# A change to a kernel

A Trainium2 kernel in raw Bass. Each change is traced through the code before it is run; then its result is given, and at the end why.

## The inputs

From the reference program:

~~~python
D_MODEL = 1024
BATCH = 1
SEQ = 512
DEPTH = 2
N_MIXERS = 2
N_GLA_LAYERS = (DEPTH + 1) // 2
N_SWA_LAYERS = DEPTH // 2
GLA_HEADS = 4
GLA_DK = D_MODEL // 2
GLA_DV = D_MODEL
GLA_HK = GLA_DK // GLA_HEADS
GLA_HV = GLA_DV // GLA_HEADS
GLA_GATE_RANK = 16
GLA_GATE_NORMALIZER = 16.0
GLA_CHUNK = 64
GLA_IN = 2 * GLA_DK + 2 * GLA_DV + GLA_GATE_RANK
SWA_HEAD_DIM = 64
SWA_Q_HEADS = D_MODEL // SWA_HEAD_DIM
SWA_GROUP = 8
SWA_KV_HEADS = SWA_Q_HEADS // SWA_GROUP
SWA_WINDOW = 128
SWA_BLOCK = SWA_WINDOW
SWA_IN = (SWA_Q_HEADS + 2 * SWA_KV_HEADS) * SWA_HEAD_DIM
D_FF = 4 * D_MODEL
NORM_EPS = 1e-6
POOL_WINDOWS = (2, 4, 8, 16)
POOL_GROUP = D_MODEL // 8
POOL_WIDTH = POOL_GROUP * len(POOL_WINDOWS)
SSM_D_INNER = D_MODEL
SSM_HEAD_DIM = 64
SSM_HEADS = SSM_D_INNER // SSM_HEAD_DIM
SSM_GROUPS = 2
SSM_STATE = 128
SSM_CONV = 4
SSM_CHUNK = 128
SSM_CONV_DIM = SSM_D_INNER + 2 * SSM_GROUPS * SSM_STATE
EVEN_IN = POOL_WIDTH + SSM_D_INNER + SSM_CONV_DIM + SSM_HEADS
def setup_inputs(seed=0):
    out = dict(first_inputs(seed))
    for name, value in second_inputs(seed + 1).items():
        if name != "x":
            out[name + "_2"] = value
    return out
def setup_inputs(seed=0):
    import zlib
    import numpy as np
    out = dict(_drawn_inputs(seed))
    spreads = {}
    factors = {'gla_b_gate_up': 8.0,
     'swa_sinks': 7.274,
     'pool_scale_2': 3.714,
     'conv_b_2': 8.0,
     'd_skip_2': 8.0,
     'ssm_norm_w_2': 4.522,
     'q_norm_w_2': 8.0,
     'kv_norm_w_2': 5.023,
     'fgate_b_2': 29.944}
    for name, (base, spread) in spreads.items():
        noise = np.random.default_rng([zlib.crc32(name.encode()), seed]).standard_normal(out[name].shape)
        drawn = base * np.exp(spread * noise) if base else spread * noise
        out[name] = __import__('jax').numpy.asarray(drawn.astype(out[name].dtype))
    for name, factor in factors.items():
        out[name] = (out[name] * factor).astype(out[name].dtype)
    return out
~~~

## The kernel

This version passes the check below. Parts that the changes do not touch are left out, as marked.

~~~python
import itertools
from contextlib import ExitStack
from dataclasses import dataclass
import numpy as np
import concourse.bass as bass
from concourse import mybir
F32 = mybir.dt.float32
F32R = mybir.dt.float32r
U32 = mybir.dt.uint32
BF16 = mybir.dt.bfloat16
ALU = mybir.AluOpType
ACT = mybir.ActivationFunctionType
AX = mybir.AxisListType.X
P = 128
# ... lines 15 to 30 left out
def shape_constants():
# ... lines 32 to 42 left out
    bands = np.zeros((P, 4, 16), np.float32)
    for g, w in enumerate((2, 4, 8, 16)):
        bands[:, g, :] = w / np.minimum(np.arange(16) + 1, w)
# ... lines 46 to 55 left out
    return k, bands.reshape(P, 64), rope
class Sig:
    def __init__(self, sem):
        self.sem, self.n, self.at = sem, 0, {}
    def tick(self, *key, by=1):
        self.n += by
        if key:
            self.at[key] = self.n
        return by
# ... lines 65 to 69 left out
    def wait_ge(self, sig, *key):
        value = sig.n if not key else sig.at[key] if self.counted else sig.at.get(key, 0)
        if self.passed.get(sig, 0) < value:
            self.passed[sig] = value
            self.e.wait_ge(sig.sem, value)
# ... lines 75 to 80 left out
def program(nc, d, out):
    with ExitStack() as ctx:
# ... lines 83 to 108 left out
        X = sb("X", [P, NT, D])
# ... lines 110 to 153 left out
        FFN_LAST = [(fHH[k // 2][:, k % 2, :], fHL[k // 2][:, k % 2, :]) for k in range(6)]
        take = region("g_", s_off, s_end)
        gQX = take("QX", [P, 4, NT, 192])
        gK = take("K", [P, 4, T])
        gKXF = take("KX", [P, 4 * NT * 192])
        gKX = gKXF[:, :].rearrange("p (h t c) -> p h t c", h=4, t=NT)
        gLN = gKXF[:, 0:NT * T].rearrange("p (t n) -> p t n", t=NT)
        gLA = take("LA", [P, NT, T])
        gKE = gLA[:, :, :].rearrange("p t (h a) -> p t h a", h=4)
        gG = take("G", [P, NT, D])
        gS = take("S", [P, 4, 256])
        gAT = take("AT", [P, 2, 4, P])
        gRK = take("RK", [P, T], F32R)
        gWG = take("WG", [P, T], F32R)
        gBL = take("BL", [P, 3, 4, 8])
        take = region("s_", s_off, s_end)
        sQ = take("Q", [P, 16, T], F32R)
        sKH = take("KH", [P, 2, T], F32R)
        sKL = take("KL", [P, 2, T], F32R)
        sV = take("V", [P, NT, P])
        sS = take("S", [P, 6, 512])
        sPT = take("PT", [P, 4, 512])
        take = region("e_", s_off, s_end)
        eXS = take("XS", [P, NT, D])
        eBC = take("BC", [P, 4, T])
        eBT = take("BT", [P, NT, 256])
        eCV = take("CV", [P, 4, T])
        eCB = take("CB", [P, 2, NT, P])
        ePH = take("PH", [P, 4, T], F32R)
        ePL = take("PL", [P, 4, T], F32R)
        eBAND = take("BAND", [P, 12, P])
        ePW = take("PW", [P, 4, P])
        eDT = take("DT", [P, 10, 64])
        eAT = take("AT", [48, T])
        eAR = take("AR", [96, T], F32R)
        take = region("eg_", gb_off, gb_end)
        eACC0 = take("ACC0", [P, NT, T])
        eDF = take("DF", [P, 2, T])
        eMEAN = eACC0[:, :, :]
        eSUM = [TB[:, :, :].rearrange("p a n -> p (a n)")[:, 528 * j:528 * j + 528] for j in range(3)]
        eFIRST = eBAND[:, 0, 0:64].rearrange("p (g n) -> p g n", g=4)
        eACC1 = TB[:, :, :].rearrange("p a (b n) -> p (a b) n", b=2)
        eST = JUNK[:, :].rearrange("p (g n) -> p g n", g=2)
        eL = at("e_L", ah_off, [P, 3, NT, P])
        eM = at("e_M", ah_off + 3 * NT * P * 4, [P, 3, NT, P])
        eXE = eBAND[:, :, :].rearrange("p (t a) n -> p t (a n)", t=3)
        eTM = at("e_TM", al_off, [P, 2, T])
        take = region("o_", s_off, s_end)
        oQ = take("Q", [P, 4, T])
        oK = take("K", [P, 4, T])
        oV = take("V", [P, NT, T])
        oMQ = take("MQ", [96, 8, T])
        oMV = take("MV", [P, NT, T])
        oROPE = take("ROPE", [P, 2 * T + P])
        oF = take("F", [P, 4, 32])
        oPT2 = take("PT2", [P, 2, 512])
        oQT = at("o_QT", ah_off + 6 * T * 4, [P, 2, T])
        oQR = at("o_QR", al_off + 6 * T * 4, [P, 2, T])
        oMK = at("o_MK", y_off, [96, 8, T])
        oFR = at("o_FR", tb_off + (D + T) * 4, [96, T], F32R)
        take = region("og_", gb_off, gb_end)
        oS = take("S", [P, 4, 512])
        oPT = take("PT", [P, 2, 512])
        mm = Sig(ctx.enter_context(nc.semaphore("matmul_done")))
        sc = Sig(ctx.enter_context(nc.semaphore("scalar_done")))
        ve = Sig(ctx.enter_context(nc.semaphore("vector_done")))
        po = Sig(ctx.enter_context(nc.semaphore("pool_done")))
        hi = Sig(ctx.enter_context(nc.semaphore("weight_hi_rounded")))
        lo = Sig(ctx.enter_context(nc.semaphore("weight_lo_rest")))
        raw = [[Sig(ctx.enter_context(nc.semaphore(f"raw_landed{b}{k}"))) for k in range(4)] for b in range(4)]
        landed = [Sig(ctx.enter_context(nc.semaphore(f"weight_landed{i}"))) for i in range(NS)]
        ld = {n: Sig(ctx.enter_context(nc.semaphore("ld_" + n))) for n in (
            "x0", "x1", "x2", "x3", "ident", "vecs", "const", "rows", "gate_up", "gains0", "gains1", "bands",
            "ln_mix0", "ln_ffn0", "rope", "key_rope", "ln_mix1", "ln_ffn1")}
        stored = Sig(ctx.enter_context(nc.semaphore("stored")))
        sigs = [mm, sc, ve, po, hi, lo, stored, *landed, *ld.values(), *itertools.chain(*raw)]
        BA, BB = [0, 1, 2, 3], [4, 5, 6, 7]
        AHL = [(AH[:, k, :], AL[:, k, :]) for k in range(8)]
        stream = []
        beside = set()
        first = {}
        mixed = {}
        raw_at = {}
        def cols(w, c0, n):
            return lambda kc: [(0, n, w[kc * P:(kc + 1) * P, c0:c0 + n])]
        def row(ap, n):
            return ap.rearrange("(o n) -> o n", o=1).broadcast_to((P, n))
        def vcol(c):
            return VC[:, c:c + 1]
        def stc(k, t):
            return ST[:, 96 + 4 * k + t:97 + 4 * k + t]
        def y_tile(t, kc):
            return Y[:, t, kc * P:(kc + 1) * P]
        def x_tile(t, kc):
            return X[:, t, kc * P:(kc + 1) * P]
        def g_tile(t, kc):
            return gG[:, t, kc * P:(kc + 1) * P]
        def width(i):
            return max(c + n for c, n, *_ in stream[i])
        def load(e, name, *pieces):
            for o, i in pieces:
                e.dma_start(o, i).then_inc(ld[name].sem, ld[name].tick(0, by=16))
        def blocks(ap):
            return ap.rearrange("p (k c) -> p k c", k=8)
        def weight_in(e, w, i):
            if i >= len(stream):
                return
            if i >= NS:
                w.wait_ge(lo, i - NS)
            for D, c, b, k in raw_at.get(i, ()):
                raw_in(e, w, D, c, b, k)
            if i in mixed:
                return
            s = i % NS
            for c, n, ap, *inner in stream[i]:
                dst = WS[:, s, c:c + n]
                if inner:
                    dst = blocks(dst)[:, :, inner[0]:inner[0] + ap.shape[2]]
                elif len(ap.shape) == 3:
                    dst = dst.rearrange("p (a b) -> p a b", a=ap.shape[1])
                e.dma_start(dst, ap).then_inc(landed[s].sem, landed[s].tick(i, by=16))
        def weight_hi(e, w, i):
            if i >= len(stream):
                return
            n, s = width(i), i % NS
            if i >= NS:
                w.wait_ge(mm, "used", i - NS)
            if i in mixed:
                source, *at = mixed[i]
                w.wait_ge(*at)
                e.activation(WH[:, s, 0:n], source, ACT.Copy).then_inc(hi.sem, hi.tick(i))
                return
            w.wait_ge(landed[s], i)
            e.activation(WH[:, s, 0:n], WS[:, s, 0:n], ACT.Copy).then_inc(hi.sem, hi.tick(i))
        def weight_lo(e, w, i):
            if i >= len(stream):
                return
            n, s = width(i), i % NS
            w.wait_ge(hi, i)
            if i in beside:
                e.tensor_tensor(blocks(WH[:, s, 0:384])[:, :, 32:48], blocks(WS[:, s, 0:384])[:, :, 32:48],
                                blocks(WH[:, s, 0:384].bitcast(F32))[:, :, 32:48], ALU.subtract).then_inc(lo.sem, lo.tick(i))
                return
            source = mixed[i][0] if i in mixed else WS[:, s, 0:n]
            e.tensor_tensor(WL[:, s, 0:n], source, WH[:, s, 0:n].bitcast(F32), ALU.subtract).then_inc(lo.sem, lo.tick(i))
# ... lines 299 to 423 left out
        def narrow(e, w, name, src, b, xs, ready, held):
            if name not in first:
                first[name] = i = len(stream)
                rows = src[:, :].rearrange("(k p) c -> p k c", p=P)
                stream.append([(0, 384, rows[:, :, 3072:3088], 0), (0, 384, rows[:, :, 3056:3088], 16),
# ... lines 429 to 456 left out
        def act_feat(e, w, name, half, banks, gain, free, js=range(4)):
            hs = slice(256 * half, 256 * half + 256)
            for j in js:
# ... lines 460 to 467 left out
                else:
                    w.wait_ge(ve, "vecs")
# ... lines 470 to 492 left out
        def act_sumsq(e, w, name, t):
            w.wait_ge(sc)
            e.activation(JUNK[:, :], X[:, t, :], ACT.Square, accum_out=stc(5, t)).then_inc(sc.sem, sc.tick("sq", name, t))
# ... lines 496 to 503 left out
        def dve_norm_out(e, w, name, t):
            w.wait_ge(po, "rstd", name, t)
            for z in range(2) if t == 3 else [0]:
                c = slice(512 * z, 512 * z + 512) if t == 3 else slice(0, D)
                e.tensor_scalar(Y[:, t, c], X[:, t, c], stc(7, t), None, ALU.mult).then_inc(
# ... lines 509 to 568 left out
        def dve_add(e, w, name, t, by_halves=False):
            w.wait_ge(po, "prstd", name, t)
            w.wait_ge(ve, "put", name, t, 1)
            for z in range(2) if by_halves else [0]:
                c = slice(512 * z, 512 * z + 512) if by_halves else slice(0, D)
                e.scalar_tensor_tensor(X[:, t, c], Y[:, t, c], stc(4, t), X[:, t, c], ALU.mult, ALU.add).then_inc(
# ... lines 575 to 682 left out
        def dve_ln_put(e, w, name, t, cg, b, scale):
            o = X[:, t, cg * 512:(cg + 1) * 512]
# ... lines 685 to 697 left out
        def dve_ln_centre(e, w, name, t, g, gtok):
            w.wait_ge(ve, "var", name, t)
            w.wait_ge(*gtok)
            e.scalar_tensor_tensor(X[:, t, :], X[:, t, :], ST[:, 64 + 2 * t:65 + 2 * t], g, ALU.subtract,
                                   ALU.mult).then_inc(ve.sem, ve.tick("centred", name, t))
        def dve_ln_out(e, w, name, t, b_):
            w.wait_ge(po, "rstd", name, t)
            w.wait_ge(ve, "centred", name, t)
            e.scalar_tensor_tensor(X[:, t, :], X[:, t, :], ST[:, 76 + t:77 + t], b_, ALU.mult, ALU.add).then_inc(
# ... lines 707 to 712 left out
        def dve_ln_last(e, w, name, b0, b1, g, b_, gtok):
# ... lines 714 to 727 left out
            e.scalar_tensor_tensor(X[:, 1, 0:512], X[:, 1, 0:512], ST[:, 77:78], b_[:, 0:512], ALU.mult, ALU.add).then_inc(
# ... lines 729 to 732 left out
            for z in range(2):
                e.scalar_tensor_tensor(X[:, 2, halves[z]], X[:, 2, halves[z]], ST[:, 68:69], g[:, halves[z]], ALU.subtract,
# ... lines 735 to 746 left out
            for i in (0, 1):
# ... lines 748 to 750 left out
                e.scalar_tensor_tensor(X[:, 3, c], p, ST[:, 79:80], b_[:, c], ALU.mult, ALU.add).then_inc(
                    ve.sem, ve.tick("x", name, 3, i))
        def dve_ln_sum(e, w, name, i, part):
            c, p = part
            w.wait_ge(ve, "part", name, 3, 1 if i else 0)
            e.scalar_tensor_tensor(p, X[:, 3, c], 1.0, p, ALU.mult, ALU.add).then_inc(ve.sem, ve.tick("put", name, 3, i))
# ... lines 757 to 783 left out
        def act_ln_close(e, w, name, nk, b1, free, last=False, b0=None):
# ... lines 785 to 794 left out
            else:
                run(late)
                for t, z in ((0, 0), (0, 1), (1, 1), (2, 0), (2, 1)):
# ... lines 798 to 800 left out
                    e.activation(X[:, t, c], X[:, t, c], ACT.Copy, scale=ST[:, 76 + t:77 + t]).then_inc(
# ... lines 802 to 805 left out
                e.activation(X[:, 3, c], p, ACT.Copy, scale=ST[:, 79:80]).then_inc(sc.sem, sc.tick("scaled", name, 3, 2))
# ... lines 807 to 810 left out
        def pool_ln_last(e, w, name, nk, b_):
            run(weight_steps(weight_lo, e, w, name + ".0", nk))
            run(weight_steps(weight_lo, e, w, name + ".1", nk))
            def add(t, z, c):
                w.wait_ge(sc, "scaled", name, t, z)
                e.tensor_tensor(X[:, t, c], X[:, t, c], b_[:, c], ALU.add).then_inc(po.sem, po.tick("x", name, t, z))
# ... lines 817 to 871 left out
        def raw_in(e, w, D, c, b, k):
# ... lines 873 to 878 left out
            e.dma_start(raw_tile(b, k), D.w[r:r + P, n:n + 512]).then_inc(raw[b][k].sem, raw[b][k].tick(D.name, c, by=16))
# ... lines 880 to 1180 left out
        FFN = [Down(f"ffn{j}", d["ffn_w_down_2"][j], hF, fOH, fOL, 2, "gated", (mm, "feat", ("ev.out", "odd.out")[j], 1, 3),
                    X, ALPHA) for j in range(2)]
# ... lines 1183 to 1305 left out
        def g_slot_free(h, k):
# ... lines 1307 to 1311 left out
            return (ve, "vecs")
        def pe_gla(e, w, held):
            def first_half():
                w.wait_ge(ld["ident"], 0)
                w.wait_ge(ld["vecs"], 0)
                e.transpose(PS[BB[0]][:, 0:NV], TB[0:NV, 0, 0:P], CK[0:NV, C_ID:C_ID + NV]).then_inc(
                    mm.sem, mm.tick("vecs"))
                held[BB[0]] = (ve, "vecs")
# ... lines 1320 to 1339 left out
            def gate_in(t):
# ... lines 1341 to 1343 left out
                w.wait_ge(ve, "gate_up")
# ... lines 1345 to 1354 left out
            def decays(h):
# ... lines 1356 to 1358 left out
                w.wait_ge(ld["const"], 0)
# ... lines 1360 to 1372 left out
                for h in range(4):
                    q = e.transpose(PS[b][:, h * P:(h + 1) * P], gK[:, h, t * P:(t + 1) * P], IDENT)
                q.then_inc(mm.sem, mm.tick("kend", t))
                held[b] = (ve, "kendt", t)
            for kc in gemm(e, w, "gla.v1", "T", cols(gw, 1536, 512), 8, AHL, gB, feats("n0"), held):
                if kc in END_STEP:
                    end_keys(END_STEP[kc])
            for t in range(NT):
                held[gB[t]] = (sc, "v", t, 1)
            def scores(t):
                b = gB[0]
                w.wait_ge(*held[b])
                w.wait_ge(po, "qdec", 3)
                w.wait_ge(ve, "kdec", 3)
                for h in range(4):
                    for z in range(2):
                        q = e.matmul(PS[b][:, h * P + 64 * z:h * P + 64 * z + 64], gKX[:, h, t, 64 * z:64 * z + P],
                                     gQX[:, h, t, 128 * z:128 * z + 64], start=True, stop=True)
                q.then_inc(mm.sem, mm.tick("att", t))
                held[b] = (ve, "att", t)
            def state(t):
                for h in range(4):
                    b = gB[1 + h // 2]
                    if h % 2 == 0:
                        w.wait_ge(*held[b])
                        w.wait_ge(ve, "kendt", t)
                        w.wait_ge(sc, "v", 3, 1)
                    q = e.matmul(PS[b][:, (h % 2) * 256:(h % 2) * 256 + 256], gKE[:, t, h, :],
                                 Y[:, t, h * 256:(h + 1) * 256], start=True, stop=True)
                    if h % 2 == 1:
                        q.then_inc(mm.sem, mm.tick("state", t, h // 2))
                        held[b] = (ve, "state", t, h)
            def outputs(t):
                k = t % 2
                for h in range(4):
                    b, oc = gOUT[h], slice((h % 2) * 256, (h % 2) * 256 + 256)
                    if h % 2 == 0:
                        w.wait_ge(*held[b])
                    w.wait_ge(ve, "att", t)
                    q = e.matmul(PS[b][:, oc], gAT[:, k, h, :], Y[:, t, h * 256:(h + 1) * 256], start=True, stop=t == 0,
                                 skip_group_check=True)
                    if t:
                        w.wait_ge(ve, "state", t - 1, 3)
                        q = e.matmul(PS[b][:, oc], gQX[:, h, t, 0:P], gS[:, h, :], start=False, stop=True,
                                     skip_group_check=True)
                    q.then_inc(mm.sem, mm.tick("gout", t))
                    held[b] = (ve, "normed", t, h)
            for kc in gemm(e, w, "gla.g0", "T", cols(gw, 2048, 512), 8, AHL, gA, feats("n0"), held, tail=1):
                if kc in (0, 4):
                    scores(kc // 4)
                    state(kc // 4)
                elif kc in (1, 5):
                    outputs(kc // 4)
            for t in range(NT):
                held[gA[t]] = (sc, "gate", t, 0)
            for kc in gemm(e, w, "gla.g1", "T", cols(gw, 2560, 512), 8, AHL, gA, feats("n0"), held, tail=2):
                if kc in (0, 4):
                    scores(2 + kc // 4)
                    if kc == 0:
                        state(2)
                elif kc in (1, 5):
                    outputs(2 + kc // 4)
            for t in range(NT):
                held[gA[t]] = (sc, "gate", t, 1)
            def gated(t):
                return (ve, "gated", t)
            def second_gated():
                pe_feat(e, w, "gla.o", g_tile, gated, 1, gD, held)
            pe_feat(e, w, "gla.o", g_tile, gated, 0, gD, held)
            pe_rms_close(e, w, "gla.out", lambda cg: cols(d["gla_w_out"][0], cg * 512, 512), 8, AHL, feats("gla.o"),
# ... lines 1443 to 1448 stand in the diff
            load(e, "vecs", (TB[0:NV, 0, 0:P], d["k_vecs"]))
            for t in range(2):
                w.wait_ge(ld[f"x{t}"], 0)
                w.wait_ge(sc)
                e.activation(JUNK[:, 0:512], X[:, t, 512:D], ACT.Square, accum_out=stc(5, t)).then_inc(
                    sc.sem, sc.tick("sq", "n0", t))
            w.wait_ge(po, "rstd", "n0", 0)
            e.activation(Y[:, 0, 0:512], X[:, 0, 0:512], ACT.Copy, scale=stc(7, 0)).then_inc(sc.sem, sc.tick("hn", "n0", 0))
            for i in range(3):
                weight_hi(e, w, i)
            act_feat(e, w, "n0", 0, BA, V_MIXPRE, [], range(2))
            weight_hi(e, w, 3)
            w.wait_ge(ld["x3"], 0)
            act_sumsq(e, w, "n0", 3)
            for i in range(4, 6):
                weight_hi(e, w, i)
                act_feat(e, w, "n0", 0, BA, V_MIXPRE, [], [i - 2])
            act_feat(e, w, "n0", 1, BA, V_MIXPRE, [])
            run(weight_steps(weight_hi, e, w, "gla.q", 8))
            w.wait_ge(ld["const"], 0)
            e.activation(MB[:, 0:2 * P], SWAM, ACT.Copy).then_inc(sc.sem, sc.tick())
            w.wait_ge(ld["ident"], 0)
            e.activation(MB[:, 2 * P:3 * P], IDENT, ACT.Copy).then_inc(sc.sem, sc.tick("masks"))
            load(e, "gains0", (GB[:, 0, :], row(d["ln_mix_post"][0], D)), (GB[:, 1, :], row(d["ln_mlp_post"][0], D)))
            w.wait_ge(ld["gate_up"], 0)
            e.activation(gWG[:, :], gE[2], ACT.Copy).then_inc(sc.sem, sc.tick("gate_up"))
            run(weight_steps(weight_hi, e, w, "gla.r", 1))
            w.wait_ge(mm, "done", "gla.r", 0)
            w.wait_ge(po, "rank0")
            e.activation(gRK[0:16, :], PS[gB[0]][0:16, :], ACT.Copy).then_inc(sc.sem, sc.tick("rank"))
            w.wait_ge(sc, "rank")
            e.activation(gRK[64:80, :], gRK[0:16, :].bitcast(F32), ACT.Copy).then_inc(sc.sem, sc.tick("rank_again"))
            for kc in weight_steps(weight_hi, e, w, "gla.k", 8):
                if kc == 4:
                    for t in range(NT):
                        w.wait_ge(ve, "gate", t)
                        e.activation(gLN[:, t, :], gLA[:, t, :], ACT.Abs).then_inc(sc.sem, sc.tick("abs", t))
                elif kc == 5:
                    for t in range(NT):
                        w.wait_ge(sc, "abs", t)
                        e.activation(gLN[:, t, :], gLN[:, t, :], ACT.Exp, scale=-1.0).then_inc(sc.sem, sc.tick("exp", t))
                elif kc == 6:
                    for t in range(NT):
                        w.wait_ge(sc, "exp", t)
                        e.activation(gLN[:, t, :], gLN[:, t, :], ACT.Ln, bias=1.0).then_inc(sc.sem, sc.tick("ln", t))
            for h in range(4):
                w.wait_ge(mm, "done", "gla.k", h)
                e.activation(gK[:, h, :], PS[gC[h]][:, :], ACT.Copy).then_inc(sc.sem, sc.tick("k", h))
            def decays(h):
                b, j = gB[h], [g_slot(h, k) for k in range(3)]
                w.wait_ge(mm, "cum", h)
                w.wait_ge(*g_slot_free(h, 0))
                e.activation(gE[j[0]], PS[b][:, :], ACT.Exp, scale=1.0 / 16).then_inc(sc.sem, sc.tick("dec", h))
                w.wait_ge(*g_slot_free(h, 1))
                e.activation(gE[j[1]], PS[b][:, :], ACT.Exp, scale=-1.0 / 16).then_inc(sc.sem, sc.tick("inv", h))
                w.wait_ge(ve, "last", h)
                e.activation(gBL[:, 1, h, :], gBL[:, 0, h, :], ACT.Exp, scale=1.0 / 16).then_inc(sc.sem, sc.tick("chunkdec", h))
                w.wait_ge(ve, "tocome", h)
                e.activation(gE[j[2]], gE[j[2]], ACT.Exp, scale=1.0 / 16).then_inc(sc.sem, sc.tick("end", h))
            for kc in weight_steps(weight_hi, e, w, "gla.v0", 8):
                if kc in DECAY_STEP:
                    decays(DECAY_STEP[kc])
            def values(cg, banks):
                for t in range(NT):
                    w.wait_ge(mm, "done", f"gla.v{cg}", t)
                    e.activation(Y[:, t, cg * 512:(cg + 1) * 512], PS[banks[t]][:, :], ACT.Copy).then_inc(
                        sc.sem, sc.tick("v", t, cg))
            values(0, gA)
            run(weight_steps(weight_hi, e, w, "gla.v1", 8))
            values(1, gB)
            w.wait_ge(sc)
            e.activation(JUNK[:, 0:16], JUNK[:, 0:16], ACT.Silu).then_inc(sc.sem, sc.tick())
            def squares(t):
                w.wait_ge(mm, "gout", t)
                for h in range(4):
                    w.wait_ge(sc)
                    e.activation(JUNK[:, 0:256], PS[gOUT[h]][:, (h % 2) * 256:(h % 2) * 256 + 256], ACT.Square,
                                 accum_out=ST[:, 80 + h:81 + h]).then_inc(sc.sem, sc.tick("gsq", t))
            def gate(t, cg):
                w.wait_ge(mm, "done", f"gla.g{cg}", t)
                e.activation(gG[:, t, cg * 512:(cg + 1) * 512], PS[gA[t]][:, :], ACT.Silu).then_inc(
                    sc.sem, sc.tick("gate", t, cg))
            for kc in weight_steps(weight_hi, e, w, "gla.g0", 7):
                if kc in (2, 5):
                    squares(kc // 4)
            for t in range(NT):
                gate(t, 0)
            run(weight_steps(weight_hi, e, w, "gla.g0", 8, 7))
            for kc in weight_steps(weight_hi, e, w, "gla.g1", 6):
                if kc in (2, 5):
                    squares(2 + kc // 4)
            for t in range(NT):
                gate(t, 1)
            act_feat(e, w, "gla.o", 0, gD, None, [(mm, "done", "gla.g1", 3)], range(2))
            run(weight_steps(weight_hi, e, w, "gla.g1", 8, 6))
            act_feat(e, w, "gla.o", 0, gD, None, [], range(2, 4))
            act_rms_close(e, w, "gla.out", 8, None, V_MLPPRE, True, [(mm, "done", "gla.out.1", 3)],
                          head=lambda: act_feat(e, w, "gla.o", 1, gD, None, []))
        def dve_gla(e, w):
            for t in range(2):
                w.wait_ge(ld[f"x{t}"], 0)
                e.scalar_tensor_tensor(Y[:, 2 + t, 0:512], X[:, t, 0:512], 1.0, X[:, t, 0:512], ALU.mult, ALU.mult,
                                       accum_out=stc(0, t)).then_inc(ve.sem, ve.tick("half_sq", t))
                w.wait_ge(ve, "half_sq", t)
                e.tensor_scalar(stc(2, t), stc(0, t), 1.0 / D, 1e-6, ALU.mult, ALU.add).then_inc(ve.sem, ve.tick("half_ms", t))
                w.wait_ge(sc, "sq", "n0", t)
                w.wait_ge(ve, "half_ms", t)
                e.scalar_tensor_tensor(stc(6, t), stc(5, t), 1.0 / D, stc(2, t), ALU.mult, ALU.add).then_inc(
                    ve.sem, ve.tick("ms", "n0", t))
            w.wait_ge(po, "rstd", "n0", 0)
            e.tensor_scalar(Y[:, 0, 512:D], X[:, 0, 512:D], stc(7, 0), None, ALU.mult).then_inc(ve.sem, ve.tick("hn", "n0", 0))
            w.wait_ge(mm, "vecs")
            e.tensor_copy(VC[:, :], PS[BB[0]][:, 0:NV]).then_inc(ve.sem, ve.tick("vecs"))
            w.wait_ge(po, "rstd", "n0", 1)
            for z in range(2):
                c = slice(512 * z, 512 * z + 512)
                e.tensor_scalar(Y[:, 1, c], X[:, 1, c], stc(7, 1), None, ALU.mult).then_inc(ve.sem, ve.tick("hn", "n0", 1, z))
            w.wait_ge(ld["x2"], 0)
            e.scalar_tensor_tensor(Y[:, 2, :], X[:, 2, :], 1.0, X[:, 2, :], ALU.mult, ALU.mult,
                                   accum_out=stc(5, 2)).then_inc(ve.sem, ve.tick("sq2"))
            w.wait_ge(ve, "sq2")
            e.tensor_scalar(stc(6, 2), stc(5, 2), 1.0 / D, 1e-6, ALU.mult, ALU.add).then_inc(
                ve.sem, ve.tick("ms", "n0", 2))
            dve_feat(e, w, "n0", 0, BA, V_MIXPRE, [], range(2))
            dve_norm_out(e, w, "n0", 2)
            dve_norm_mid(e, w, "n0", 3)
            dve_feat(e, w, "n0", 0, BA, V_MIXPRE, [], [2])
            dve_norm_out(e, w, "n0", 3)
            dve_feat(e, w, "n0", 0, BA, V_MIXPRE, [], [3])
            dve_feat(e, w, "n0", 1, BA, V_MIXPRE, [])
            e.tensor_tensor(PAIR[:, :], CK[0:96, C_ID:C_ID + 16], CK[0:96, C_ID + 32:C_ID + 48], ALU.add).then_inc(
                ve.sem, ve.tick("pair"))
            w.wait_ge(ld["rows"], 0)
            e.tensor_scalar(NSINK[:, :], ROWS[:, R_SINK:R_SINK + 16], -1.0, None, ALU.mult).then_inc(
                ve.sem, ve.tick("nsink"))
            for h in range(4):
                w.wait_ge(mm, "done", "gla.q", h)
                e.tensor_scalar(outer(gQX, h), halves(PS[gA[h]][:, :]), 128.0 ** -0.5, None, ALU.mult).then_inc(
                    ve.sem, ve.tick("q", h))
            w.wait_ge(sc, "gate_up")
            e.tensor_tensor(gWG[64:80, :], gE[2][64:80, :], gWG[64:80, :].bitcast(F32), ALU.subtract).then_inc(
                ve.sem, ve.tick("gate_up"))
            w.wait_ge(mm, "done", "gla.r", 0)
            w.wait_ge(po, "rank0")
            e.tensor_copy(gRK[96:112, :], PS[gB[0]][32:48, :]).then_inc(ve.sem, ve.tick())
            w.wait_ge(sc, "rank")
            e.tensor_tensor(gRK[32:48, :], PS[gB[0]][0:16, :], gRK[0:16, :].bitcast(F32), ALU.subtract).then_inc(
                ve.sem, ve.tick("rank"))
            for t in range(NT):
                w.wait_ge(mm, "gate", t)
                e.tensor_tensor(gLA[:, t, :], PS[gA[t]][:, :], ROWS[:, R_BG:R_BG + 512], ALU.add).then_inc(
                    ve.sem, ve.tick("gate", t))
            for t in range(NT):
                w.wait_ge(sc, "ln", t)
                e.scalar_tensor_tensor(gLA[:, t, :], gLA[:, t, :], 0.0, gLN[:, t, :], ALU.min, ALU.subtract).then_inc(
                    ve.sem, ve.tick("loga", t))
            for h in range(4):
                b3, j = PS[gB[h]][:, :].rearrange("p (n c) -> p n c", c=64), [g_slot(h, k) for k in range(3)]
                w.wait_ge(sc, "inv", h)
                e.tensor_copy(gBL[:, 0, h, :], b3[:, :, 63]).then_inc(ve.sem, ve.tick("last", h))
                w.wait_ge(ve, "last", h)
                w.wait_ge(*g_slot_free(h, 2))
                e.tensor_tensor(gE[j[2]].rearrange("p (n c) -> p n c", c=64),
                                gBL[:, 0, h, :].rearrange("p (n o) -> p n o", o=1).broadcast_to((P, 8, 64)), b3,
                                ALU.subtract).then_inc(ve.sem, ve.tick("tocome", h))
                w.wait_ge(sc, "k", h)
                w.wait_ge(ve, "loga", 3)
                e.tensor_tensor(outer(gKX, h), halves(gK[:, h, :]), halves(gE[j[1]]), ALU.mult).then_inc(
                    ve.sem, ve.tick("kinv", h))
                w.wait_ge(sc, "end", h)
                w.wait_ge(ve, "kinv", h)
                ka, kb = (halves(gK[:, h, :])[:, :, z, :] for z in range(2))
                ea, eb = (halves(gE[j[2]])[:, :, z, :] for z in range(2))
                e.tensor_tensor(gKX[:, h, :, 64:128], ka, ea, ALU.mult).then_inc(ve.sem, ve.tick("kcross", h))
# ... lines 1623 to 1685 left out
            dve_rms_close(e, w, "gla.out", None, GB[:, 0, :], (ld["gains0"], 0), V_MLPPRE, True,
                          [(mm, "done", "gla.out.1", 3)], head=lambda: dve_feat(e, w, "gla.o", 1, gD, None, []))
        def pool_gla(e, w):
            e.memset(gRK[:, :].bitcast(F32), 0.0).then_inc(po.sem, po.tick("rank0"))
            e.memset(gE[2], 0.0).then_inc(po.sem, po.tick("gate_up0"))
            for t in range(2):
                w.wait_ge(ld["ident"], 0)
# ... lines 1693 to 2017 left out
        def swa_bias(t, cg):
            return GB[:, 2, cg * 512:(cg + 1) * 512], (ld["gains1"], 0)
        def act_swa(e, w):
            act_feat(e, w, "mlp0", 1, BA, V_MIXPRE + 8, [])
            w.wait_ge(ve, "vecs")
# ... lines 2023 to 2060 left out
            load(e, "gains1", (GB[:, 0, :], row(d["ln_mix_post"][1], D)), (GB[:, 1, :], row(d["ln_mlp_post"][1], D)),
                 (GB[:, 2, :], row(d["swa_b_out"][0], D)))
            act_rms_close(e, w, "swa.out", 8, swa_bias, V_MLPPRE + 8, True, [(mm, "done", "swa.out.1", 3)])
        def dve_swa(e, w):
# ... lines 2065 to 2095 left out
            dve_rms_close(e, w, "swa.out", swa_bias, GB[:, 0, :], (ld["gains1"], 0), V_MLPPRE + 8, True,
# ... lines 2097 to 2134 left out
        CONV_PART = ["ev.x0", "ev.x1", "ev.bc"]
# ... lines 2136 to 2154 left out
        def pe_even(e, w, held):
            run(gemm(e, w, "ev.u", "F", cols(ew, 0, 512), 8, AHL, eA, feats("mlp1"), held,
                     head=lambda: pe_feat(e, w, "mlp1", x_tile, lambda t: (ve, "x", "mlp1", t), 1, BA, held)))
            def pool_mix(g):
                b = eA[g]
                w.wait_ge(ld["bands"], 0)
# ... lines 2161 to 2201 left out
            for kc in gemm(e, w, "ev.x0", "F", cols(ew, 1536, 512), 8, AHL, eX0, feats("mlp1"), held,
# ... lines 2203 to 2220 left out
            for kc in gemm(e, w, "ev.x1", "F", cols(ew, 2048, 512), 8, AHL, eB, feats("mlp1"), held):
# ... lines 2222 to 2232 left out
            def decay_rows():
# ... lines 2234 to 2238 left out
                q.then_inc(mm.sem, mm.tick("rows"))
                held[b] = (ve, "rows")
# ... lines 2241 to 2264 left out
            def seg(u):
                b = eA[2 + u % 2]
                w.wait_ge(*held[b])
                w.wait_ge(ve, "rows")
# ... lines 2269 to 2317 left out
        def act_even(e, w):
            w.wait_ge(mm, "done", "mlp1.1", 3)
            load(e, "bands", (eBAND[:, 0, 0:64], d["k_band"]),
# ... lines 2321 to 2361 left out
            for kc in weight_steps(weight_hi, e, w, "ev.x0", 8):
# ... lines 2363 to 2380 left out
            for g in range(2):
                for kc in weight_steps(weight_hi, e, w, ("ev.x1", "ev.z0")[g], 8):
# ... lines 2383 to 2405 left out
            for kc in weight_steps(weight_hi, e, w, "ev.z1", 6):
                if kc == 1:
                    w.wait_ge(mm, "rows")
                    w.wait_ge(sc, "rows0")
                    e.activation(eAR[0:16, :], PS[eA[3]][0:16, :], ACT.Copy).then_inc(sc.sem, sc.tick("rows"))
# ... lines 2411 to 2438 left out
        def dve_even(e, w):
# ... lines 2440 to 2442 left out
            def pool_mean(g):
# ... lines 2444 to 2456 left out
                w.wait_ge(ld["bands"], 0)
# ... lines 2458 to 2524 left out
            w.wait_ge(sc, "rows")
            e.tensor_tensor(eAR[32:48, :], PS[eA[3]][0:16, :], eAR[0:16, :].bitcast(F32), ALU.subtract).then_inc(
                ve.sem, ve.tick("rows"))
# ... lines 2528 to 2603 left out
            dve_ln_close(e, w, "ev.out", BB, BA, ALPHA, GB[:, 0, :], GB[:, 1, :], (ld["ln_mix0"], 0),
                         [(mm, "done", "ev.out.1", 3)])
        def pool_even(e, w):
# ... lines 2607 to 2612 left out
            for part in ("ev.x0", "ev.x1", "ev.z0"):
# ... lines 2614 to 2662 left out
        def causal_group(fox, t):
# ... lines 2664 to 2671 left out
            def mla_score(e, w, o, h, first):
                w.wait_ge(ve, "mk", 3)
                w.wait_ge(ld["key_rope"], 0)
# ... lines 2675 to 2685 left out
        def pe_odd(e, w, held):
# ... lines 2687 to 2704 left out
            def rotate(x, n, b, *key):
                if held.get(b):
                    w.wait_ge(*held[b])
                w.wait_ge(ld["rope"], 0)
# ... lines 2709 to 2860 left out
        def dve_odd(e, w):
# ... lines 2862 to 2923 left out
            dve_ln_close(e, w, "odd.out", BA, BB, ALPHA, GB[:, 0, :], GB[:, 1, :], (ld["ln_mix1"], 0),
# ... lines 2925 to 2943 left out
            e.tensor_tensor(ST[:, 12:16], ST[:, 8:12], CK[:, C_PW:C_PW + 4], ALU.pow).then_inc(po.sem, po.tick("cqrstd"))
            for part, nk in (("odd.k", 8), ("odd.v", 8), ("odd.rope", 4)):
                run(weight_steps(weight_lo, e, w, part, nk))
            for kc in weight_steps(weight_lo, e, w, "odd.mk", 2):
                w.wait_ge(mm, "qrot", kc)
                e.tensor_tensor(oQR[:, kc, :], oQR[:, kc, :], COS, ALU.mult).then_inc(po.sem, po.tick("qcos", kc))
                w.wait_ge(po, "qcos", kc)
                w.wait_ge(ve, "qrot", kc)
                for j in range(4):
                    js = slice(32 * j, 32 * j + 32)
                    e.tensor_tensor(oMQ[64:96, 4 * kc + j, :], oQR[js, kc, :], oQT[js, kc, :], ALU.add).then_inc(
                        po.sem, po.tick("rope", kc))
                    w.wait_ge(po, "rope", kc)
            for part, nk in (("odd.mv", 2), ("odd.nope", 4)):
                run(weight_steps(weight_lo, e, w, part, nk))
            pool_ln_close(e, w, "odd.out", 8)
        def tensor(e, w):
            held = {}
            pe_gla(e, w, held)
            pe_mlp(e, w, "mlp0", 0, feats("gla.out"), held,
                   lambda: pe_feat(e, w, "gla.out", y_tile, hn("gla.out"), 1, BA, held),
                   lambda: pe_feat(e, w, "gla.out", y_tile, hn("gla.out"), 0, BA, held, [3]))
            pe_feat(e, w, "mlp0", y_tile, hn("mlp0"), 0, BA, held)
            pe_swa(e, w, held)
            pe_mlp(e, w, "mlp1", 1, feats("swa.out"), held,
                   lambda: pe_feat(e, w, "swa.out", y_tile, hn("swa.out"), 1, BA, held))
            pe_feat(e, w, "mlp1", x_tile, lambda t: (ve, "x", "mlp1", t), 0, BA, held)
            pe_even(e, w, held)
            pe_ffn(e, w, "ffn0", 0, feats("ev.out"), held,
                   lambda: pe_feat(e, w, "ev.out", x_tile, lambda t: (ve, "x", "ev.out", t), 1, BA, held))
            pe_feat(e, w, "ffn0", x_tile, lambda t: (ve, "x", "ffn0", t), 0, BB, held)
            pe_odd(e, w, held)
            pe_ffn(e, w, "ffn1", 1, feats("odd.out"), held,
                   lambda: pe_feat(e, w, "odd.out", x_tile, lambda t: (ve, "x", "odd.out", t), 1, BB, held))
        def scalar(e, w):
            def gains(name, layer, x):
                w.wait_ge(ve, "x", x, 3)
                load(e, name, (GB[:, 0, :], row(d["ln_ffn_g_2"][layer], D)), (GB[:, 1, :], row(d["ln_ffn_b_2"][layer], D)))
            act_gla(e, w)
            act_mlp(e, w, "mlp0", 0, V_MIXPRE + 8, True, lambda: act_feat(e, w, "gla.out", 1, BA, V_MLPPRE, []))
            act_swa(e, w)
            act_mlp(e, w, "mlp1", 1, None, False, lambda: act_feat(e, w, "swa.out", 1, BA, V_MLPPRE + 8, []))
            act_even(e, w)
            act_ffn(e, w, "ffn0", 0, lambda: act_feat(e, w, "ev.out", 1, BA, None, []),
                    lambda: gains("ln_ffn0", 0, "ev.out"), False)
            act_odd(e, w)
            act_ffn(e, w, "ffn1", 1, lambda: act_feat(e, w, "odd.out", 1, BB, None, []),
                    lambda: gains("ln_ffn1", 1, "odd.out"), True)
            w.wait_ge(ve, "x", "ffn1", 3, 1)
            e.dma_start(out[0, 3 * P:4 * P, 512:768], X[:, 3, 512:768]).then_inc(stored.sem, stored.tick(by=16))
        def vector(e, w):
            dve_gla(e, w)
            dve_mlp(e, w, "mlp0", 0, GB[:, 1, :], (ld["gains0"], 0), V_MIXPRE + 8, True,
                    lambda: dve_feat(e, w, "gla.out", 1, BA, V_MLPPRE, []))
            dve_swa(e, w)
            dve_mlp(e, w, "mlp1", 1, GB[:, 1, :], (ld["gains1"], 0), None, False,
                    lambda: dve_feat(e, w, "swa.out", 1, BA, V_MLPPRE + 8, []))
            dve_even(e, w)
            dve_ffn(e, w, "ffn0", 0, lambda: dve_feat(e, w, "ev.out", 1, BA, None, []), (ld["ln_ffn0"], 0), False)
            dve_odd(e, w)
            dve_ffn(e, w, "ffn1", 1, lambda: dve_feat(e, w, "odd.out", 1, BB, None, []), (ld["ln_ffn1"], 0), True)
        def gpsimd(e, w):
            pool_gla(e, w)
            pool_mlp(e, w, "mlp0", 0, True)
            pool_swa(e, w)
            pool_mlp(e, w, "mlp1", 1, False)
            pool_even(e, w)
            pool_ffn(e, w, "ffn0", 0, False)
            pool_odd(e, w)
            pool_ffn(e, w, "ffn1", 1, True)
# ... lines 3014 to 3020 stand in the diff
            x_in(2)
            x_in(3)
            for i in range(4, NS):
                weight_in(e, w, i)
            load(e, "const", (CK[:, C_PW + 16:], d["k_const"][:, C_PW + 16:]))
            load(e, "rows", (ROWS[:, :], row(d["k_rows"], NR_)))
            w.wait_ge(po, "gate_up0")
            load(e, "gate_up", *[(gE[2][32 * j:32 * j + 16, :], d["gla_w_gate_up"][0, :, :]) for j in range(4)])
            for i in range(NS, len(stream)):
                weight_in(e, w, i)
            w.wait_ge(po, "x", "ffn1", 0, 0)
            w.wait_ge(po, "x", "ffn1", 0, 1)
            e.dma_start(out[0, 0:P, :], X[:, 0, :]).then_inc(stored.sem, stored.tick(by=16))
            h0, h1 = slice(0, 512), slice(512, D)
            for t, done, z, c in ((1, ve, 0, h0), (1, po, 1, h1), (2, po, 0, h0), (2, po, 1, h1), (3, po, 2, slice(768, D)),
                                  (3, ve, 0, h0)):
                w.wait_ge(done, "x", "ffn1", t, z)
                e.dma_start(out[0, t * P:(t + 1) * P, c], X[:, t, c]).then_inc(stored.sem, stored.tick(by=16))
            w.wait_ge(stored)
        for engine in (tensor, scalar, vector, gpsimd, sync):
            engine(Count(), Waits(Count(), False))
        for s in sigs:
            s.n = 0
        block = ctx.enter_context(nc.Block())
        @block.tensor
        def _(e):
            tensor(e, Waits(e, True))
        @block.scalar
        def _(e):
            scalar(e, Waits(e, True))
        @block.vector
        def _(e):
            vector(e, Waits(e, True))
        @block.gpsimd
        def _(e):
            gpsimd(e, Waits(e, True))
        @block.sync
        def _(e):
            sync(e, Waits(e, True))
_INS = ["x", "ln_mix_pre", "ln_mix_post", "ln_mlp_pre", "ln_mlp_post", "gla_w_in", "gla_w_gate_up", "gla_b_gate_up",
        "gla_g_norm", "gla_w_out", "swa_w_in", "swa_b_in", "swa_sinks", "swa_w_out", "swa_b_out", "mlp_w_up",
        "mlp_w_down", "even_w_in_2", "pool_w_2", "pool_scale_2", "conv_w_2", "conv_b_2", "dt_bias_2", "a_log_2",
        "d_skip_2", "ssm_norm_w_2", "even_w_out_2", "odd_w_in_2", "fgate_b_2", "q_norm_w_2", "w_uq_2", "kv_norm_w_2",
        "w_ukv_2", "odd_w_out_2", "ffn_w_gate_2", "ffn_w_up_2", "ffn_w_down_2", "ln_mix_g_2", "ln_mix_b_2",
        "ln_ffn_g_2", "ln_ffn_b_2"]
def kernel(**inputs):
    import numpy as _np
    import concourse.bacc as _bacc
    from concourse import mybir as _mybir
    from concourse.bass_utils import run_bass_kernel_spmd as _run
    nc = _bacc.Bacc("TRN2", target_bir_lowering=False, num_devices=1)
    arrays, d = {}, {}
    k_const, k_band, k_rope = shape_constants()
    given = [(n, _np.ascontiguousarray(inputs[n])) for n in _INS]
    given += [("k_const", k_const), ("k_band", k_band), ("k_rope", k_rope)]
    bi = inputs["swa_b_in"][0]
    vecs = [inputs["ln_mix_pre"], inputs["ln_mlp_pre"], bi, inputs["pool_scale_2"],
            inputs["conv_w_2"], inputs["conv_b_2"], inputs["ssm_norm_w_2"], inputs["q_norm_w_2"],
            inputs["kv_norm_w_2"]]
    rows = [inputs["gla_b_gate_up"], inputs["gla_g_norm"], inputs["swa_sinks"], inputs["dt_bias_2"],
            inputs["a_log_2"], inputs["d_skip_2"], inputs["fgate_b_2"]]
    given += [("k_vecs", _np.concatenate([_np.ravel(v) for v in vecs]).reshape(NV, P)),
              ("k_rows", _np.concatenate([_np.ravel(v) for v in rows]))]
    for name, a in given:
        arrays[f"in_{name}_dram"] = a
        d[name] = nc.dram_tensor(f"in_{name}_dram", a.shape, _mybir.dt.from_np(a.dtype), kind="ExternalInput").ap()
    out = nc.dram_tensor("out_0_dram", (1, T, D), _mybir.dt.float32, kind="ExternalOutput").ap()
    program(nc, d, out)
    r = _run(nc, [arrays], core_ids=[0])
    return r.results[0]["out_0_dram"]
~~~

## The check

Each version is built for the chip and then run in the instruction-level simulator with its race detector on. The run must end, and the outputs must be finite and agree with the reference within bounds. A version can fail by a data race, a semaphore race, a deadlock, NaN or inf, wrong values, a read of memory that it has not written, or a refusal by the build. The simulator fills memory that was never written with NaN and refuses most reads of bytes that still belong to an earlier tile.

## Change 1, to the kernel above

~~~diff
--- before.py
+++ after.py
@@ -1443,6 +1443,7 @@
                          held, evict="put", head=second_gated)
             pe_feat(e, w, "gla.out", y_tile, lambda t: (ve, "hn", "gla.out", t), 0, BA, held, range(3))
         def act_gla(e, w):
+            e.dma_start(X[64:P, 0, :], d["x"][0, 64:P, :]).then_inc(ld["x0"].sem, ld["x0"].tick(0, by=16))
             w.wait_ge(po, "rank0")
             e.activation(JUNK[:, 0:16], gRK[:, 0:16].bitcast(F32), ACT.Square).then_inc(sc.sem, sc.tick())
             load(e, "ident", (CK[:, 0:C_PW + 16], d["k_const"][:, 0:C_PW + 16]))
@@ -3014,7 +3015,7 @@
         def sync(e, w):
             def x_in(t):
                 e.dma_start(X[:, t, :], d["x"][0, t * P:(t + 1) * P, :]).then_inc(ld[f"x{t}"].sem, ld[f"x{t}"].tick(0, by=16))
-            x_in(0)
+            e.dma_start(X[0:64, 0, :], d["x"][0, 0:64, :]).then_inc(ld["x0"].sem, ld["x0"].tick(0, by=16))
             x_in(1)
             for i in range(4):
                 weight_in(e, w, i)
~~~

### Trace

1. Hunk 1 adds, at the head of `act_gla`, a DMA on the scalar queue: `X[64:P, 0, :]` from `d["x"][0, 64:P, :]`, incrementing `ld["x0"]` by 16 under key 0. Hunk 2 replaces `x_in(0)` at the head of `sync` by a DMA of `X[0:64, 0, :]` from rows 0 to 63, incrementing the same semaphore by 16 under the same key 0. Buffers: X tile 0; semaphore: `ld_x0`. No PSUM, no new tile.

2. Shapes and bytes. `X = sb("X", [P, NT, D])`, so `X[64:P, 0, :]` is 64 partitions by 1024 fp32, and `d["x"][0, 64:P, :]` is [64, 1024]. The other half is [64, 1024] on both sides. Together they cover partitions 0..127 once each, with no overlap. Source and destination are both the input's dtype as before, so no cast is asked of an HWDGE queue. Partition start 64 is plain for a DMA, and the partition comes from dim 0. Legal.

3. What value do the waiters take? `Sig.tick(self, *key, by=1)` does `self.n += by` and `self.at[key] = self.n`. The wait is `value = sig.at[key] if self.counted else sig.at.get(key, 0)`. The counting pass runs `for engine in (tensor, scalar, vector, gpsimd, sync)`: scalar ticks first, n = 16, at[(0,)] = 16; sync ticks next, n = 32, at[(0,)] = 32. After it, `for s in sigs: s.n = 0` resets n but keeps `at`.

4. Second pass: would the emission overwrite `at` with a smaller number before waiters read it? The blocks are emitted tensor, scalar, vector, gpsimd, sync. In the scalar block, the added DMA calls `ld["x0"].tick(0, by=16)` with n = 0, giving n = 16 and at[(0,)] = 16. That overwrites 32. The sync block restores 32 only at the end.

5. Is there a guard in `tick` against this? The printed body is complete: `self.n += by`, `if key: self.at[key] = self.n`, `return by`. No guard. So between the scalar block's first line and the sync block, `at[(0,)]` is 16.

6. Who reads the key in that window? In `act_gla`, `w.wait_ge(ld[f"x{t}"], 0)` with t = 0 comes after the added DMA: value 16. In `dve_gla`, `w.wait_ge(ld[f"x{t}"], 0)` with t = 0 is in the vector block: value 16. Both are one half short of 32. A tensor-block wait would have read 32, but the printed ones there concern "ident", "vecs" and later ones.

7. Does the multi-piece `load` show the same trap closed? `load(e, "gains0", ...)` ticks twice on one engine within one call, so the last tick restores the full value before any later reader; "gate_up" ticks four times in sync, whose block comes last, while its reader in scalar sees the counting pass's 64. Those stand. The x0 split differs because its two ticks lie in two engine blocks with readers between.

8. What does a wait of 16 permit? Two DMAs in flight, from SP and ACT, increment one semaphore, each by 16. The Trainium skill's DMA page says that with two DMAs sharing a semaphore, early engine completions of the second can fill the count, so 16 need not mean either has landed whole. The `Square` of `X[:, 0, 512:D]` on scalar reads all 128 partitions with only that wait; so does the vector `scalar_tensor_tensor` of `X[:, 0, 0:512]`.

9. Do other lines order the scalar read after both DMAs? The preceding scalar waits are `w.wait_ge(po, "rank0")` (a memset of gRK) and `w.wait_ge(sc)`; neither waits for x0. Issue on the scalar queue does not mean completion. Vector's first instruction has only the x0 wait. Nothing closes it.

10. Which name fits? The wait for 16 can be met by either queue's increments, or a mixture, while 32 is the full count: that is a wait which different increments can meet. The data access behind it is also unordered: the DMA write of the later half against the read of X. Both spring from one wait. Even with 32 the two DMAs' joint sum would be sound, since only all increments reach 32.

11. Remaining places. `passed` caches per-engine values and is unaffected. `load(e, "ident")` and "vecs" keep own semaphores. No deadlock: 16 is reachable. Space is unchanged.

12. Weighing. The certain fault is the threshold of 16 on a semaphore that two unordered queues raise to 32. The detector is expected to meet the ambiguous wait itself first; a data race on X tile 0 is the close second, and an unwritten read the third. Forecast: a semaphore race.

Verdict before the run: it fails with a semaphore race (chance of passing: 4 in 100).

### Result

The version failed with a semaphore race.

~~~text
SemaphoreRace: Activation (I-13571) waits for semaphore $128 ld_x0 >= 16, which can be met by SP (I-22511) (incremented it to 16) and also by Activation (I-13565) (incremented it to 32): on hardware the wait may pass after either.
~~~

## Trying a fix

Steps 4 and 6: the reported `ld_x0 >= 16` on Activation is the overwritten `at[(0,)]`; SP (I-22511) and Activation (I-13565) supply the two increments. Vector's wait shares it. Giving the scalar tick its own key preserves the counted 32 under key 0 for both readers.

~~~diff
--- before.py
+++ after.py
@@ -1444,5 +1444,5 @@
             pe_feat(e, w, "gla.out", y_tile, lambda t: (ve, "hn", "gla.out", t), 0, BA, held, range(3))
         def act_gla(e, w):
-            e.dma_start(X[64:P, 0, :], d["x"][0, 64:P, :]).then_inc(ld["x0"].sem, ld["x0"].tick(0, by=16))
+            e.dma_start(X[64:P, 0, :], d["x"][0, 64:P, :]).then_inc(ld["x0"].sem, ld["x0"].tick(1, by=16))
             w.wait_ge(po, "rank0")
             e.activation(JUNK[:, 0:16], gRK[:, 0:16].bitcast(F32), ACT.Square).then_inc(sc.sem, sc.tick())
~~~

Key 0 is then ticked only in `sync`, where n reaches 32 in both passes, so the scalar and vector waits take 32, which needs both halves whole. Two queues also raise `stored`, waited for at its total, in the passing kernel, so the detector should accept a full sum. No count, semaphore or byte is added. The remaining risk is a reader in left-out lines, which under key 0 would also get 32. Chance of passing: 94 in 100.

The patched version passed the check.

The run confirms that a wait for 32 on one semaphore raised from two queues passes the detector, and that the outputs stay right; the patched version was not run on a chip. The patch cures the fault: the wait needs both halves, and the readers use all 128 partitions. It gives up no part of the change: the load stays split over two queues. No other printed place needs mending.

## Why change 1 failed

A wait for at least a count is sound when the increments that it did not count come after the wait, or after the increments that it counted. The half that a wait for 16 leaves out is ordered after neither. In the kernel before the change a single `x_in(0)` DMA raised `ld_x0`, so 16 was the full count and nothing was left out.

On a chip the result could be wrong: `Square` reads all 128 partitions of `X[:, 0, 512:D]`. The Trainium skill's DMA page says two DMAs in flight on one semaphore can fill each other's count, and records stale partitions on trn2. Not run on hardware here.

The trace in hindsight. The forecast was right, by the right cause. Step 4 decided it, and step 6 names the readers; both hold. The message settles the choice of name in steps 10 and 12: the detector reported the ambiguous wait. The data race that those steps also named was not reported; in the patched version the printed scalar and vector readers wait for both halves, so it is gone there. No deciding step rested on left-out lines.

To carry over. When one load is split over two queues on a shared semaphore, recompute the threshold at the point where each wait is emitted: here a replayed counter reset it to 16 of 32, which either DMA could meet.
